# A change to a kernel

A Trainium2 kernel in Tile for eight cores. Each change is traced through the code before it is run; then its result is given, and at the end why.

## The inputs

From the reference program:

~~~python
D_MODEL = 1024
BATCH = 1
SEQ = 256
DEPTH = 2
HEAD_DIM = 64
ROPE_THETA = 10000.0
NORM_EPS = 1e-6
N_BRANCH = 4
BRANCH_W = 4 * HEAD_DIM
A_HEADS = 4
A_BLOCK = 256
A_TOPK = 3
B_HEADS = 4
B_CMP_LEN = 32
B_CMP_STRIDE = 16
B_CMP_HIDDEN = 256
B_SLC_LEN = 64
B_SLC_TOPN = 16
B_WINDOW = 512
C_HEADS = 4
D_HEADS = 4
D_PATTERNS = ((128, 1), (512, 4), (2048, 16))
GATHER_QBLOCK = 32
DENSE_QBLOCK = 128
IN_SIZES = (
    BRANCH_W, BRANCH_W, BRANCH_W, BRANCH_W,
    BRANCH_W, 6 * HEAD_DIM, BRANCH_W, 3 * B_HEADS,
    3 * BRANCH_W, BRANCH_W,
    3 * len(D_PATTERNS) * D_HEADS * HEAD_DIM, BRANCH_W,
    N_BRANCH * D_MODEL,
)
IN_WIDTH = sum(IN_SIZES)
kernel_name = 'hybrid_moba_nsa_stickbreak_dilated'
_drawn_inputs = setup_float32
def setup_float32(seed: int = 0) -> dict:
    key = jax.random.key(0)
    ks = jax.random.split(key, 9)
    f32 = jnp.float32
    x = jax.random.normal(ks[0], (BATCH, SEQ, D_MODEL), f32)
    norm_w = 1.0 + 0.02 * jax.random.normal(ks[1], (DEPTH, D_MODEL), f32)
    w_in = jax.random.normal(ks[2], (DEPTH, D_MODEL, IN_WIDTH), f32) * D_MODEL ** -0.5
    nsa_cmp_pos = 0.02 * jax.random.normal(ks[3], (DEPTH, 2, B_CMP_LEN, HEAD_DIM), f32)
    nsa_cmp_w1 = jax.random.normal(ks[4], (DEPTH, 2, B_CMP_LEN * HEAD_DIM, B_CMP_HIDDEN), f32) * (B_CMP_LEN * HEAD_DIM) ** -0.5
    nsa_cmp_w2 = jax.random.normal(ks[5], (DEPTH, 2, B_CMP_HIDDEN, HEAD_DIM), f32) * B_CMP_HIDDEN ** -0.5
    w_up = jax.random.normal(ks[6], (DEPTH, N_BRANCH, BRANCH_W, D_MODEL), f32) * BRANCH_W ** -0.5
    w_out = jax.random.normal(ks[7], (DEPTH, D_MODEL, D_MODEL), f32) * D_MODEL ** -0.5
    final_norm_w = 1.0 + 0.02 * jax.random.normal(ks[8], (D_MODEL,), f32)
    return {'x': x, 'norm_w': norm_w, 'w_in': w_in, 'nsa_cmp_pos': nsa_cmp_pos,
            'nsa_cmp_w1': nsa_cmp_w1, 'nsa_cmp_w2': nsa_cmp_w2, 'w_up': w_up,
            'w_out': w_out, 'final_norm_w': final_norm_w}
def setup_float32(seed=0):
    import zlib
    import numpy as np
    out = dict(_drawn_inputs(seed))
    spreads = {}
    factors = {'norm_w': 4.807, 'nsa_cmp_pos': 8.0, 'final_norm_w': 2.994}
    for name, (base, spread) in spreads.items():
        noise = np.random.default_rng([zlib.crc32(name.encode()), seed]).standard_normal(out[name].shape)
        drawn = base * np.exp(spread * noise) if base else spread * noise
        out[name] = __import__('jax').numpy.asarray(drawn.astype(out[name].dtype))
    for name, factor in factors.items():
        out[name] = (out[name] * factor).astype(out[name].dtype)
    return out
def setup_inputs():
    return {k: jnp.asarray(v).astype(jnp.bfloat16) for k, v in setup_float32(0).items()}
~~~

## The kernel

This version passes the check below.

~~~python
import numpy as np
import ml_dtypes
import concourse.bass as bass
from concourse import mybir
AX = ("core_a", "core_b", "hbm")
BF = mybir.dt.bfloat16
F32 = mybir.dt.float32
HF = mybir.dt.float16
ALU = mybir.AluOpType
ACTF = mybir.ActivationFunctionType
X = mybir.AxisListType.X
XY = mybir.AxisListType.XY
NEG = -1e30
EPS = 1e-6
def input_shard_spec():
    return {
        "w_up": (None, None, None, AX),
        "w_out": (None, None, AX),
        "final_norm_w": (AX,),
    }
def _bf_consts():
    q = np.arange(128)[:, None]
    k = np.arange(128)[None, :]
    ident = np.eye(128, dtype=np.float32)
    rot = np.zeros((128, 128), np.float32)
    for h in range(2):
        for d in range(32):
            rot[h * 64 + d + 32, h * 64 + d] = -1.0
            rot[h * 64 + d, h * 64 + d + 32] = 1.0
    neg = lambda ok: np.where(ok, 0.0, NEG).astype(np.float32)
    causal = k <= q
    masks = [
        neg(causal),
        neg(k >= q),
        neg(causal & ((q - k) % 4 == 0)),
        neg((q - k) % 4 == 0),
        neg(causal & ((q - k) % 16 == 0)),
        neg((q - k) % 16 == 0),
        neg(k < q),
    ]
    j = np.arange(128)[:, None]
    upper = (j >= k).astype(np.float32)
    ones = np.ones((128, 128), np.float32)
    kk = np.arange(128)[:, None]
    qq = np.arange(128)[None, :]
    nm = np.where(kk < qq, -1.0, 0.0).astype(np.float32)
    return np.concatenate([ident, rot, *masks, upper, ones, nm, -ones, nm], axis=1).astype(ml_dtypes.bfloat16)
def _rope_consts():
    half = 32
    inv = (np.float32(10000.0) ** (-np.arange(half, dtype=np.float32) / np.float32(half))).astype(np.float32)
    ang = np.arange(256, dtype=np.float32)[None, :] * inv[np.arange(128) % 32][:, None]
    return np.concatenate([np.cos(ang), np.sin(ang)], axis=1).astype(np.float16)
def _f32_consts():
    starts = np.arange(15) * 16
    tok = np.arange(256).reshape(2, 128).T
    vis = (starts[None, None, :] + 31) <= tok[:, :, None]
    add = np.where(vis, 0.0, NEG).astype(np.float32).reshape(128, 30)
    v01 = vis.astype(np.float32).reshape(128, 30)
    ident = np.eye(128, dtype=np.float32)
    ones = np.ones((128, 128), np.float32)
    return np.concatenate([add, v01, ident, ones, 2.0 * ident], axis=1).astype(np.float32)
def _flags():
    lo = (np.arange(128) < 64).astype(np.float32)
    hi = 1.0 - lo
    z = np.zeros(128, np.float32)
    o = np.ones(128, np.float32)
    t0 = [o, o, hi, z, z, z, lo, o]
    t1 = [hi, hi, o, o, 0.125 * lo, lo, z, z]
    return np.stack([np.stack(t0, 1), np.stack(t1, 1)], 0).reshape(256, 8).astype(np.float32)
T_GROUPS = [
    ((0, 64), 1932), ((1024, 64), 2956),
    ((256, 64), 2188), ((1408, 0), 3724),
    ((1024, 64), 3212), ((1536, 0), 3468),
    ((1280, 0), 3980), ((1344, 0), 4236),
]
N_GROUPS = [
    ((512, 64), 2444), ((1472, 0), 4492), ((1600, 0), 4748), ((1600, 0), 5004),
    ((768, 64), 2700), ((1664, 64), 5260),
]
def kernel(tc, ins, outs):
    nc = tc.nc
    out = outs[0]
    G8 = [list(range(8))]
    pid = nc.partition_id()
    typ = nc.snap(pid % 2)
    cb = nc.inline_tensor(_bf_consts(), name="cb_tab")
    cf = nc.inline_tensor(_f32_consts(), name="cf_tab")
    cg = nc.inline_tensor(_flags(), name="cg_tab")
    cr = nc.inline_tensor(_rope_consts(), name="cr_tab")
    w_in, nw, pos, w1, w2 = (ins[k] for k in ("w_in", "norm_w", "nsa_cmp_pos", "nsa_cmp_w1", "nsa_cmp_w2"))
    w_up, w_out, fnw, xin = ins["w_up"], ins["w_out"], ins["final_norm_w"], ins["x"]
    from contextlib import ExitStack
    ET = mybir.EngineType
    with ExitStack() as st:
        cp = st.enter_context(tc.sbuf_pool(name="cp", bufs=1))
        wp = st.enter_context(tc.sbuf_pool(name="wp", bufs=1))
        ap = st.enter_context(tc.sbuf_pool(name="ap", bufs=2))
        aq = st.enter_context(tc.sbuf_pool(name="aq", bufs=1))
        pa = st.enter_context(tc.psum_pool(name="pa", bufs=8))
        st.enter_context(tc.manual_schedule(engines={ET.PE, ET.DVE, ET.Activation, ET.SP}))
        def psum(shape, dt=F32):
            return pa.tile(shape, dt, name="a", tag="a")
        xn = cp.tile([128, 2, 1024], BF, name="xn")
        for t in range(2):
            nc.sync.dma_start(out=xn[:, t, :], in_=xin[0, t * 128:t * 128 + 128, :])
        warm = cp.tile([128, 8], F32, name="warm")
        nc.gpsimd.memset(warm[:], 0.0)
        nc.scalar.activation(warm[:], warm[:], ACTF.Tanh)
        onest = cp.tile([128, 128], BF, name="onest")
        nc.gpsimd.memset(onest[:], 1.0)
        ones = onest[:]
        pw = psum([128, 128])
        for _ in range(43):
            nc.tensor.matmul(pw[:], ones, ones, start=True, stop=True)
        spid = nc.sync.partition_id()
        s_t = nc.sync.snap(spid % 2)
        s_i = nc.sync.snap(spid // 2)
        s_i64 = nc.sync.snap(s_i * 64)
        s_it = nc.sync.snap(s_i64 * s_t)
        v_i8 = nc.vector.snap((nc.vector.partition_id() // 2) * 8)
        def off(g):
            (b0, s0), b1 = g
            e = s_t * (b1 - b0) + b0
            if s0 == 64:
                return e + s_i64
            return e + s_it
        FL = cp.tile([128, 8], F32, name="FL")
        nc.sync.dma_start(out=FL[:], in_=cg[bass.ds(s_t * 128, 128), :])
        CS = cp.tile([128, 2, 256], HF, name="CS")
        nc.scalar.dma_start(out=CS[:].rearrange("p a b -> p (a b)"), in_=cr[:, :])
        CB = cp.tile([128, 256], BF, name="CB")
        nc.scalar.dma_start(out=CB[:], in_=cb[:, 0:256])
        NW = cp.tile([128, 8], BF, name="NW")
        nc.scalar.dma_start(out=NW[:], in_=nw[0, :].rearrange("(k p) -> p k", p=128))
        WT, WN, WM, W1, W2, WU, WO, PE_T = [], [], [], [], [], [], [], []
        for l in range(2):
            WT.append([wp.tile([128, 8, 128], BF, name=f"WT{l}{n}") for n in range(4)])
            WN.append(wp.tile([128, 8, 400], BF, name=f"WN{l}"))
            W1.append(wp.tile([128, 8, 256], BF, name=f"W1{l}"))
            PE_T.append(wp.tile([128, 8], BF, name=f"PE{l}"))
            W2.append(wp.tile([128, 2, 2, 64], BF, name=f"W2{l}"))
            WM.append([wp.tile([128, 8, 128], BF, name=f"WM{l}{b}") for b in range(4)])
            WU.append(wp.tile([128, 4, 2, 128], BF, name=f"WU{l}"))
            WO.append(wp.tile([128, 8, 128], BF, name=f"WO{l}"))
        def gate_on(tile_el, src_el):
            if src_el is not None:
                nc.gpsimd.tensor_copy(tile_el, src_el)
        def load_T(l, n, after=None):
            gate_on(WT[l][n][0:1, 0, 0:128:64], after)
            for h in range(2):
                nc.sync.dma_start(out=WT[l][n][:, :, h * 64:h * 64 + 64],
                                  in_=w_in[l, :, bass.ds(off(T_GROUPS[2 * n + h]), 64)].rearrange("(k p) c -> p k c", p=128))
        def load_W1(l, after=None):
            for kv in range(2):
                gate_on(W1[l][kv * 64:kv * 64 + 1, 0, 0:2], None if after is None else after[kv * 64:kv * 64 + 1, 0, 0:2])
            for kv in range(2):
                nc.sync.dma_start(out=PE_T[l][kv * 64:kv * 64 + 64, :], in_=pos[l, kv, bass.ds(s_i * 8, 8), :].rearrange("s d -> d s"))
            for kv in range(2):
                nc.sync.dma_start(out=W1[l][kv * 64:kv * 64 + 64, :, :], in_=w1[l, kv, bass.ds(s_i * 512, 512), :].rearrange("(s d) h -> d s h", d=64))
        def load_N(l, gs, after=None):
            t = WN[l]
            gate_on(t[0:1, 0, gs[0] * 64:gs[0] * 64 + 2], after)
            for n in gs:
                nc.sync.dma_start(out=t[:, :, n * 64:n * 64 + 64], in_=w_in[l, :, bass.ds(off(N_GROUPS[n]), 64)].rearrange("(k p) c -> p k c", p=128))
            if 4 in gs:
                nc.sync.dma_start(out=t[:, :, 384:393], in_=w_in[l, :, bass.ds(s_i + 1920, 9)].rearrange("(k p) c -> p k c", p=128))
        def load_W2(l, after=None):
            gate_on(W2[l][0:1, 0, 0, 0:2], after)
            for kv in range(2):
                nc.sync.dma_start(out=W2[l][:, kv, :, :], in_=w2[l, kv, :, :].rearrange("(h p) d -> p h d", p=128))
        def load_M(l, after=None):
            gate_on(WM[l][0][0:1, 0, 0:2], after)
            for b in range(4):
                nc.sync.dma_start(out=WM[l][b][:], in_=w_in[l, :, bass.ds(spid * 128 + (5516 + b * 1024), 128)].rearrange("(k p) c -> p k c", p=128))
        def load_U(l):
            for b in range(4):
                h0 = (b % 2) * 64
                nc.sync.dma_start(out=WU[l][h0:h0 + 64, :, b // 2, :], in_=w_up[l, b, :, :].rearrange("(i p) c -> p i c", p=64))
        def load_O(l, after=None):
            gate_on(WO[l][0:1, 0, 0:2], after)
            nc.sync.dma_start(out=WO[l][:], in_=w_out[l, :, :].rearrange("(k p) c -> p k c", p=128))
        load_T(0, 3)
        load_W1(0)
        load_T(0, 0)
        load_T(0, 1)
        CM = cp.tile([128, 8 * 128], BF, name="CM")
        nc.sync.dma_start(out=CM[:], in_=cb[:, 256:10 * 128])
        load_T(0, 2)
        load_N(0, (4, 5, 0, 1, 2, 3))
        load_W2(0)
        CF = cp.tile([128, 60 + 384], F32, name="CF")
        nc.sync.dma_start(out=CF[:], in_=cf[:, :])
        xsl = cp.tile([128, 2, 128], BF, name="xsl")
        nc.sync.dma_start(out=xsl[:], in_=xin[0, :, bass.ds(spid * 128, 128)].rearrange("(t p) d -> p t d", p=128))
        load_M(0)
        load_U(0)
        NW1 = cp.tile([128, 1], BF, name="NW1")
        nc.sync.dma_start(out=NW1[:], in_=nw[1, bass.ds(spid * 128, 128)].unsqueeze(1))
        FNW = cp.tile([128, 128], BF, name="FNW")
        nc.sync.dma_start(out=FNW[:], in_=fnw[:].partition_broadcast(128))
        nw1h = cp.tile([128, 1], F32, name="nw1h")
        nc.gpsimd.tensor_scalar(nw1h[:], NW1[:], 0.5, None, ALU.mult)
        ident = CB[:, 0:128]
        rot = CB[:, 128:256]
        mk = lambda n: CM[:, n * 128:n * 128 + 128]
        upper = mk(7)
        nmt = cp.tile([128, 384], BF, name="nmt")
        nc.gpsimd.memset(nmt[:, 128:256], -1.0)
        for c in (0, 2):
            nc.gpsimd.tensor_scalar(nmt[:, c * 128:c * 128 + 128], upper, -1.0, None, ALU.add)
        nmask = nmt[:]
        addm = CF[:, 0:30]
        vis01 = CF[:, 30:60]
        identf = CF[:, 60:188]
        onesf = CF[:, 188:316]
        ident2 = CF[:, 316:444]
        QZ = []
        for n in range(4):
            z = cp.tile([128, 256], HF, name=f"QZ{n}")
            nc.gpsimd.memset(z[:], 0.0)
            QZ.append(z)
        Vn = []
        T3 = []
        for l in range(2):
            v = cp.tile([128, 2, 4, 65], HF, name=f"Vn{l}")
            nc.gpsimd.memset(v[:], 1.0)
            Vn.append(v)
            v = cp.tile([128, 272], HF, name=f"T3{l}")
            nc.gpsimd.memset(v[:], 0.0)
            T3.append(v)
        vcx = cp.tile([15, 65], HF, name="vcx")
        nc.gpsimd.memset(vcx[:], 1.0)
        eps4 = cp.tile([128, 1], F32, name="eps4")
        nc.gpsimd.memset(eps4[:], 4.0 * EPS)
        mhalf = cp.tile([128, 2], F32, name="mhalf")
        nc.gpsimd.memset(mhalf[:], -0.5)
        def rms_rstd(ss, n, sc, eps):
            v = cp.tile([128, 2], F32, name=f"var{n}")
            if eps is None:
                nc.vector.tensor_scalar(v[:], ss[:], sc, EPS, ALU.mult, ALU.add)
            else:
                nc.vector.tensor_add(v[:], ss[:], eps[:])
            r = cp.tile([128, 2], F32, name=f"rstd{n}")
            nc.gpsimd.tensor_tensor(r[:], v[:], mhalf[:], ALU.pow)
            h = cp.tile([128, 2], F32, name=f"rstdh{n}")
            nc.gpsimd.tensor_scalar(h[:], r[:], 0.5, None, ALU.mult)
            return r, h
        def bcast_diag(r, n, dt=F32):
            dgs = []
            for t in range(2):
                dg = cp.tile([128, 128], dt, name=f"dgb{n}{t}")
                nc.vector.tensor_scalar(dg[:], ident if dt == HF else identf, r[:, t:t + 1], None, ALU.mult)
                dgs.append(dg)
            return dgs
        def bcast_mm(dgs, n):
            b = cp.tile([128, 256], F32, name=f"rb{n}")
            p = psum([128, 256])
            for t in range(2):
                nc.tensor.matmul(p[:, t * 128:t * 128 + 128], ones if dgs[t].dtype == HF else onesf, dgs[t][:], start=(t == 0), stop=(t == 1))
            nc.scalar.copy(b[:], p[:])
            return b
        ident16 = cp.tile([128, 128], HF, name="ident16")
        nc.gpsimd.tensor_copy(ident16[:], ident)
        ident16 = ident16[:]
        XT = cp.tile([128, 8, 260], HF, name="XT0")
        ss0 = cp.tile([128, 2], F32, name="ss0")
        for t in range(2):
            junk = aq.tile([128, 1024], BF, name="junk")
            nc.scalar.activation(junk[:], xn[:, t, :], ACTF.Square, accum_out=ss0[:, t:t + 1])
        r0, r0h = rms_rstd(ss0, 0, 1.0 / 1024.0, None)
        r0q = cp.tile([128, 2], F32, name="r0q")
        nc.gpsimd.tensor_mul(r0q[:], r0[:], r0[:])
        eps1 = cp.tile([128, 2], F32, name="eps1")
        nc.gpsimd.tensor_scalar(eps1[:], r0q[:], EPS, None, ALU.mult)
        NWf = cp.tile([128, 8], F32, name="NWf")
        nc.vector.tensor_copy(NWf[:], NW[:])
        xh = cp.tile([128, 2, 1024], HF, name="xh")
        for t in range(2):
            nc.vector.tensor_scalar(xh[:, t, :], xn[:, t, :], r0[:, t:t + 1], None, ALU.mult)
        CT = cp.tile([128, 4, 2, 256], HF, name="CT")
        def build_ct(n):
            nc.vector.tensor_scalar(CT[:, n, 0, :], CS[:, 0, :], FL[:, n:n + 1], FL[:, 4 + n:5 + n], ALU.mult, ALU.add)
            nc.vector.tensor_scalar(CT[:, n, 1, :], CS[:, 1, :], FL[:, n:n + 1], None, ALU.mult)
        for k in range(8):
            pt = psum([128, 256], HF)
            for t in range(2):
                nc.tensor.transpose(pt[:, t * 128:t * 128 + 128], xh[:, t, k * 128:k * 128 + 128], ident16)
            if k % 2 == 0:
                nc.vector.tensor_scalar(XT[:, k, 0:256], pt[:], NWf[:, k:k + 1], None, ALU.mult)
            else:
                nc.scalar.activation(XT[:, k, 0:256], pt[:], ACTF.Copy, scale=NWf[:, k:k + 1])
        for n in (3, 0, 1, 2):
            build_ct(n)
        xres = cp.tile([128, 256], F32, name="xres0")
        def filler(n, rhs=None):
            p = psum([128, 512])
            r = CM[:, 0:512] if rhs is None else rhs
            for _ in range(n):
                nc.tensor.matmul(p[:, 0:r.shape[-1]], ident, r, start=True, stop=True)
        def allgather(dst, src, stream=None):
            with tc.collective(replica_groups=G8, shared_outs=[dst[:]], sems=1, stream=stream) as cc:
                (recv,) = cc.sems
                inc = cc.remote_dma_broadcast_einops(dst[:], src[:], remote_sem=recv, repeat="R p f -> S p R f")
                cc.wait_inc(recv, inc, acquire=[dst[:]])
        for l in range(2):
            if l == 0:
                rsc, rsch, rb = [1.0, 1.0], [0.5, 0.5], None
            else:
                rstd, rstdh = rms_rstd(ss, 1, None, eps1)
                rsc, rsch = [rstd[:, t:t + 1] for t in range(2)], [rstdh[:, t:t + 1] for t in range(2)]
            pT, CSs = {}, {}
            def proj_T(n):
                pT[n] = psum([128, 256])
                for k in range(8):
                    nc.tensor.matmul(pT[n][:], WT[l][n][:, k, :], XT[:, k, 0:256], start=(k == 0), stop=(k == 7))
                cs = ap.tile([128, 2, 256], HF, name="cs")
                nc.vector.tensor_mul(cs[:], pT[n][:].unsqueeze(1).to_broadcast([128, 2, 256]), CT[:, n, :, :])
                CSs[n] = cs
            def evac(dst, src, cols):
                if l == 0:
                    nc.scalar.copy(dst, src)
                else:
                    nc.vector.tensor_mul(dst, src, cols)
            TT = [None] * 4
            def rope(n):
                cs = CSs[n]
                pr = psum([128, 256])
                nc.tensor.matmul(pr[:], ident, cs[:, 0, :], start=True, stop=False)
                nc.tensor.matmul(pr[:], rot, cs[:, 1, :], start=False, stop=True)
                if n % 2 == 0:
                    evac(QZ[n][0:64, :], pr[0:64, :], rb and rb[0:64, :])
                    evac(QZ[n + 1][64:128, :], pr[64:128, :], rb and rb[64:128, :])
                else:
                    tt = T3[l] if n == 3 else ap.tile([128, 256], HF, name="TT1")
                    evac(tt[:, 0:256], pr[:], rb and rb[:])
                    TT[n] = tt
            gr = ap.tile([128, 2, 137], F32, name="gr")
            V = Vn[l]
            def proj_NG(t):
                pg = psum([128, 137])
                for k in range(8):
                    nc.tensor.matmul(pg[:], XT[:, k, t * 128:t * 128 + 128], WN[l][:, k, 256:393], start=(k == 0), stop=(k == 7))
                return pg
            def proj_NV(t, ks=(0, 8), pv=None):
                if pv is None:
                    pv = psum([128, 256])
                for k in range(*ks):
                    nc.tensor.matmul(pv[:], XT[:, k, t * 128:t * 128 + 128], WN[l][:, k, 0:256], start=(k == 0), stop=(k == 7))
                return pv
            ge = ap.tile([128, 2, 137], F32, name="ge")
            sil = ap.tile([128, 2, 128], F32, name="sil")
            gs = ap.tile([128, 2, 9], F32, name="gs")
            def v_ev(t, pn):
                nc.scalar.activation(V[:, t, :, 0:64], pn[:].rearrange("p (u d) -> p u d", u=4), ACTF.Copy, scale=rsc[t])
            def e_ev(t, pn):
                nc.scalar.activation(ge[:, t, :], pn[:], ACTF.Tanh, scale=rsch[t])
            def g_ev(t, pn):
                nc.vector.tensor_scalar(gr[:, t, :], pn[:], rsch[t], None, ALU.mult)
            def gate(t, s=True):
                if s:
                    nc.vector.tensor_scalar(gs[:, t, :], ge[:, t, 128:137], 1.0, 0.5, ALU.add, ALU.mult)
                nc.vector.scalar_tensor_tensor(sil[:, t, :], ge[:, t, 0:128], 1.0, gr[:, t, 0:128], ALU.add, ALU.mult)
            if l == 1:
                dgb = bcast_diag(rstd, 1, HF)
            proj_T(3)
            proj_T(0)
            if l == 1:
                rb = bcast_mm(dgb, 1)
            rope(3)
            blk = aq.tile([128, 8, 15], HF, name="blk")
            nc.vector.tensor_tensor(
                blk[:], T3[l][:, bass.ds(v_i8, 240)].rearrange("p (n s) -> p s n", s=16)[:, 0:8, :],
                PE_T[l][:].unsqueeze(2).to_broadcast([128, 8, 15]), ALU.add)
            proj_T(1)
            hp = aq.tile([128, 60], HF, name="hp")
            for kv in range(2):
                a0 = kv * 64
                ph = psum([128, 2, 15])
                for h in range(2):
                    for s in range(8):
                        nc.tensor.matmul(ph[:, h, :], W1[l][a0:a0 + 64, s, h * 128:h * 128 + 128], blk[a0:a0 + 64, s, :], start=(s == 0), stop=(s == 7))
                nc.scalar.copy(hp[:, kv * 30:kv * 30 + 30], ph[:].rearrange("p b c -> p (b c)"))
            HG = aq.tile([128, 8, 60], HF, name="HG")
            allgather(HG, hp, "mlp")
            rope(0)
            rope(1)
            proj_T(2)
            if l == 0:
                filler(2)
            if l == 1:
                load_N(1, (0, 1, 2, 3), hp[0:1, 0:2])
                load_M(1)
                load_U(1)
            pay = ap.tile([128, 256], HF, name="pay")
            sig = aq.tile([128, 4, 256], F32, name="sig")
            def merge_mm(b, ks=(0, 8), pm=None):
                if pm is None:
                    pm = psum([128, 256])
                for k in range(*ks):
                    nc.tensor.matmul(pm[:], WM[l][b][:, k, :], XT[:, k, 0:256], start=(k == 0), stop=(k == 7))
                return pm
            def merge_ev(b, pm):
                if l == 0:
                    mm = pm
                else:
                    mm = ap.tile([128, 256], F32, name="mm")
                    nc.vector.tensor_mul(mm[:], pm[:], rb[:])
                nc.scalar.activation(sig[:, b, :], mm[:], ACTF.Tanh, scale=0.5)
            def merge(bs):
                for b in bs:
                    merge_ev(b, merge_mm(b))
            def sm_score(q, k, mask):
                dm, om = mask
                s = psum([128, 384])
                nc.tensor.matmul(s[:, 0:128], q[:, 0:128], k[:, 0:128], start=True, stop=False)
                nc.tensor.matmul(s[:, 0:128], ident, dm, start=False, stop=True)
                nc.tensor.matmul(s[:, 128:384], q[:, 128:256], k[:, 0:256], start=True, stop=False)
                if om is not None:
                    nc.tensor.matmul(s[:, 128:256], ident, om, start=False, stop=False)
                nc.tensor.matmul(s[:, 256:384], ident, dm, start=False, stop=True)
                return s
            def diag(m, name, eng):
                d = ap.tile([128, 128], BF, name=name)
                eng.tensor_scalar(d[:], ident, m, -1.0, ALU.mult, ALU.mult)
                return d
            def sm_st(units, masks, u):
                q, k = units[u]
                dm, om = masks[u]
                p = psum([128, 384])
                nc.tensor.matmul(p[:, 0:256], k[:, 0:128], q[:, 0:256], start=True, stop=False)
                nc.tensor.matmul(p[:, 256:384], k[:, 128:256], q[:, 128:256], start=False, stop=False)
                nc.tensor.matmul(p[:, 0:128], dm, ident, start=False, stop=False)
                if om is not None:
                    nc.tensor.matmul(p[:, 128:256], om, ident, start=False, stop=False)
                nc.tensor.matmul(p[:, 256:384], dm, ident, start=False, stop=False)
                return p
            def sm_dg(p, dgs, du):
                nc.tensor.matmul(p[:, 0:128], ones, dgs[0, du][:], start=False, stop=False)
                nc.tensor.matmul(p[:, 128:256], ones, dgs[1, du][:], start=False, stop=False)
                nc.tensor.matmul(p[:, 256:384], ones, dgs[1, du][:], start=False, stop=True)
            def sm_exp(p, u):
                e = ap.tile([128, 384], HF, name=f"pt{u}")
                nc.scalar.activation(e[:], p[:], ACTF.Exp, scale=0.125)
                return e
            def finish(N, qbs=(0, 1)):
                pt = psum([128, len(qbs) * 128], HF)
                for qb in qbs:
                    nc.tensor.transpose(pt[:, (qb - qbs[0]) * 128:(qb - qbs[0]) * 128 + 128], N[:, qb, :], ident16)
                nc.scalar.copy(pay[:, qbs[0] * 128:qbs[0] * 128 + len(qbs) * 128], pt[:])
            with tc.If(typ < 1) as cmp:
                units = [(QZ[0], TT[1]), (QZ[1], TT[1]), (QZ[1], QZ[3])]
                masks = [(mk(0), None)] * 3
                m = ap.tile([128, 3, 2], F32, name="mx")
                dgs = {}
                def umax(u, qb):
                    nc.vector.tensor_reduce(m[:, u, qb:qb + 1], ss_[u][:, qb * 128:128 + qb * 256], X, ALU.max)
                def udg(u, qb, eng):
                    dgs[qb, u] = diag(m[:, u, qb:qb + 1], f"dg{qb}{u}", eng)
                ss_ = [sm_score(*units[u], masks[u]) for u in range(2)]
                for qb in range(2):
                    umax(0, qb)
                for qb in range(2):
                    udg(0, qb, nc.gpsimd)
                rope(2)
                ps = [sm_st(units, masks, u) for u in range(2)]
                pg = [None, None]
                if l == 1:
                    pg[0] = proj_NG(0)
                ss_.append(sm_score(*units[2], masks[2]))
                ps.append(sm_st(units, masks, 2))
                if l == 0:
                    filler(3)
                for qb in range(2):
                    umax(1, qb)
                for qb in range(2):
                    udg(1, qb, nc.gpsimd)
                hx = ap.tile([128, 60], F32, name="hx")
                h2 = ap.tile([128, 60], F32, name="h2")
                hg = ap.tile([128, 2, 2, 15], HF, name="hg")
                umax(2, 0)
                nc.vector.tensor_reduce(hx[:], HG[:, 0::2, :].rearrange("p r c -> p c r"), X, ALU.add)
                nc.vector.tensor_mul(h2[:], hx[:], hx[:])
                umax(2, 1)
                nc.vector.tensor_scalar(h2[:], h2[:], 0.044715, 1.0, ALU.mult, ALU.add)
                udg(2, 0, nc.vector)
                nc.vector.tensor_mul(h2[:], h2[:], hx[:])
                udg(2, 1, nc.vector)
                pts = [None] * 3
                pk = psum([128, 128])
                kc = ap.tile([64, 15], HF, name="kc")
                def cmp_kv():
                    for h in range(2):
                        nc.tensor.matmul(pk[0:64, 0:15], W2[l][:, 0, h, :], hg[:, 0, h, :], start=(h == 0), stop=(h == 1))
                    for h in range(2):
                        nc.tensor.matmul(pk[0:15, 64:128], hg[:, 1, h, :], W2[l][:, 1, h, :], start=(h == 0), stop=(h == 1))
                    nc.vector.tensor_scalar(kc[:], pk[0:64, 0:15], 0.5, None, ALU.mult)
                    nc.vector.tensor_scalar(vcx[:, 0:64], pk[0:15, 64:128], 0.5, None, ALU.mult)
                if l == 1:
                    e_ev(0, pg[0])
                for u in range(2):
                    sm_dg(ps[u], dgs, u)
                    pts[u] = sm_exp(ps[u], u)
                nc.scalar.activation(h2[:], h2[:], ACTF.Tanh, scale=0.7978845608028654)
                nc.vector.scalar_tensor_tensor(hg[:].rearrange("p a b c -> p (a b c)"), h2[:], 1.0, hx[:], ALU.add, ALU.mult)
                if l == 0:
                    pg[0] = proj_NG(0)
                    e_ev(0, pg[0])
                else:
                    pg[1] = proj_NG(1)
                sm_dg(ps[2], dgs, 2)
                pts[2] = sm_exp(ps[2], 2)
                if l == 0:
                    pg[1] = proj_NG(1)
                e_ev(1, pg[1])
                pv = proj_NV(0, (0, 4))
                cmp_kv()
                for t in range(2):
                    g_ev(t, pg[t])
                    gate(t)
                proj_NV(0, (4, 8), pv)
                v_ev(0, pv)
                psc = psum([128, 2, 15])
                for qb in range(2):
                    nc.tensor.matmul(psc[:, qb, :], QZ[2][0:64, qb * 128:qb * 128 + 128], kc[:], start=True, stop=True)
                sc = ap.tile([128, 2, 15], F32, name="sc")
                nc.vector.tensor_tensor(sc[:].rearrange("p a b -> p (a b)"), psc[:].rearrange("p a b -> p (a b)"), addm, ALU.add)
                mc = ap.tile([128, 2], F32, name="mc")
                nc.vector.tensor_reduce(mc[:], sc[:], X, ALU.max)
                nc.vector.tensor_tensor(sc[:], sc[:], mc[:].unsqueeze(2).to_broadcast([128, 2, 15]), ALU.subtract)
                nc.scalar.activation(sc[:], sc[:], ACTF.Exp, scale=0.125)
                pct = ap.tile([15, 256], HF, name="pct")
                pcb = ap.tile([128, 2, 15], HF, name="pcb")
                w = ap.tile([128, 2, 3], F32, name="wr")
                wc = ap.tile([128, 2], F32, name="wc")
                tm = ap.tile([128, 2, 3, 64], F32, name="tm")
                os_ = ap.tile([128, 2, 64], F32, name="os")
                oc = ap.tile([128, 2, 64], F32, name="oc")
                N = ap.tile([128, 2, 128], HF, name="N")
                pos_ = [None, None]
                def po_mm(qb):
                    po = pos_[qb] = psum([128, 195])
                    for u in range(3):
                        o = po[:, u * 65:u * 65 + 65]
                        nc.tensor.matmul(o, pts[u][:, qb * 128:qb * 128 + 128], V[:, 0, u, :], start=True, stop=(qb == 0))
                        if qb == 1:
                            nc.tensor.matmul(o, pts[u][:, 256:384], V[:, 1, u, :], start=False, stop=True)
                def po_w(qb):
                    po = pos_[qb]
                    nc.vector.reciprocal(w[:, qb, :], po[:, 64::65])
                    nc.vector.tensor_mul(w[:, qb, 1:3], w[:, qb, 1:3], gs[:, qb, 4:9:4])
                def po_ev(qb):
                    po = pos_[qb]
                    nc.vector.tensor_mul(tm[:, qb, :, :], po[:].rearrange("p (u d) -> p u d", u=3)[:, :, 0:64], w[:, qb, :].unsqueeze(2).to_broadcast([128, 3, 64]))
                    nc.gpsimd.tensor_mul(N[:, qb, 0:64], tm[:, qb, 0, :], sil[:, qb, 0:64])
                    nc.vector.tensor_add(os_[:, qb, :], tm[:, qb, 1, :], tm[:, qb, 2, :])
                pv = proj_NV(1, (0, 4))
                po_mm(0)
                proj_NV(1, (4, 8), pv)
                v_ev(1, pv)
                po_w(0)
                nc.vector.tensor_mul(pcb[:].rearrange("p a b -> p (a b)"), sc[:].rearrange("p a b -> p (a b)"), vis01)
                po_ev(0)
                pm0 = merge_mm(0, (0, 4))
                ppt = psum([128, 256], HF)
                for qb in range(2):
                    nc.tensor.transpose(ppt[0:15, qb * 128:qb * 128 + 128], pcb[:, qb, :], ident16)
                nc.vector.tensor_copy(pct[:], ppt[0:15, :])
                po_mm(1)
                nc.vector.reciprocal(w[:, 1, :], pos_[1][:, 64::65])
                merge_mm(0, (4, 7), pm0)
                poc = psum([128, 2, 65])
                for qb in range(2):
                    nc.tensor.matmul(poc[:, qb, :], pct[:, qb * 128:qb * 128 + 128], vcx[:], start=True, stop=True)
                merge_mm(0, (7, 8), pm0)
                nc.vector.tensor_scalar(wc[:], poc[:, :, 64], 1e-30, None, ALU.max)
                nc.vector.tensor_mul(w[:, 1, 1:3], w[:, 1, 1:3], gs[:, 1, 4:9:4])
                nc.vector.reciprocal(wc[:], wc[:])
                nc.vector.tensor_mul(tm[:, 1, :, :], pos_[1][:].rearrange("p (u d) -> p u d", u=3)[:, :, 0:64], w[:, 1, :].unsqueeze(2).to_broadcast([128, 3, 64]))
                nc.gpsimd.tensor_mul(N[:, 1, 0:64], tm[:, 1, 0, :], sil[:, 1, 0:64])
                nc.vector.tensor_mul(wc[:], wc[:], gs[:, :, 0])
                for qb in range(2):
                    nc.scalar.activation(oc[:, qb, :], poc[:, qb, 0:64], ACTF.Copy, scale=wc[:, qb:qb + 1])
                nc.vector.tensor_add(os_[:, 1, :], tm[:, 1, 1, :], tm[:, 1, 2, :])
                nc.vector.tensor_add(os_[:], os_[:], oc[:])
                nc.vector.tensor_mul(N[:, :, 64:128], os_[:], sil[:, :, 64:128])
                pm1 = merge_mm(1)
                if l == 1:
                    pm2 = merge_mm(2, (0, 4))
                finish(N)
                merge_ev(0, pm0)
                merge_ev(1, pm1)
                if l == 1:
                    merge_mm(2, (4, 8), pm2)
                else:
                    pm2 = merge_mm(2)
                merge_ev(2, pm2)
                merge([3])
            with cmp.Else():
                pz = psum([128, 384])
                q, k = QZ[0], TT[1]
                nc.tensor.matmul(pz[:, 0:256], k[:, 0:128], q[:, 0:256], start=True, stop=False)
                nc.tensor.matmul(pz[:, 256:384], k[:, 128:256], q[:, 128:256], start=False, stop=True)
                units = [(QZ[1], TT[1]), (QZ[2], TT[3]), (QZ[3], TT[3])]
                masks = [(mk(0), mk(1)), (mk(2), mk(3)), (mk(4), mk(5))]
                m = ap.tile([128, 2, 3], F32, name="mj")
                def jmax(u):
                    for qb in range(2):
                        nc.vector.tensor_reduce(m[:, qb, u:u + 1], ss_[u][:, qb * 128:128 + qb * 256], X, ALU.max)
                ss_ = [sm_score(*units[0], masks[0])]
                jmax(0)
                rope(2)
                sp = aq.tile([128, 384], F32, name="sp")
                nc.scalar.activation(sp[:], pz[:], ACTF.Softplus)
                nc.scalar.activation(warm[:], warm[:], ACTF.Tanh)
                ps = [sm_st(units, masks, 0)]
                if l == 1:
                    pg = proj_NG(0)
                    e_ev(0, pg)
                for u in (1, 2):
                    ss_.append(sm_score(*units[u], masks[u]))
                Lf = aq.tile([128, 384], F32, name="Lf")
                Lh = aq.tile([128, 384], HF, name="Lh")
                Ll = aq.tile([128, 384], HF, name="Ll")
                jmax(1)
                jmax(2)
                mm2 = ap.tile([128, 2], F32, name="mj2")
                nc.vector.tensor_reduce(mm2[:], m[:], X, ALU.max)
                dgs = {(qb, 0): diag(mm2[:, qb:qb + 1], f"dg{qb}0", nc.vector) for qb in range(2)}
                nc.vector.tensor_mul(Lf[:], sp[:], nmask)
                nc.scalar.copy(Lh[:], Lf[:])
                nc.vector.tensor_sub(Ll[:], Lf[:], Lh[:])
                for u in (1, 2):
                    ps.append(sm_st(units, masks, u))
                if l == 0:
                    filler(4)
                if l == 0:
                    pg = proj_NG(0)
                    e_ev(0, pg)
                g_ev(0, pg)
                pv = proj_NV(0)
                v_ev(0, pv)
                gate(0, False)
                pts = []
                for u in range(3):
                    sm_dg(ps[u], dgs, 0)
                    pts.append(sm_exp(ps[u], u))
                nc.tensor.matmul(pz[:, 0:128], mk(6), ident, start=False, stop=False, skip_group_check=True)
                nc.tensor.matmul(pz[:, 256:384], mk(6), ident, start=False, stop=False, skip_group_check=True)
                for n, L in enumerate((Lh, Ll)):
                    nc.tensor.matmul(pz[:, 0:384], upper, L[:], start=False, stop=False, skip_group_check=True)
                    nc.tensor.matmul(pz[:, 128:256], ones, L[:, 256:384], start=False, stop=(n == 1), skip_group_check=True)
                pc = aq.tile([128, 384], HF, name="pc")
                nc.scalar.activation(pc[:], pz[:], ACTF.Exp)
                pg = proj_NG(1)
                e_ev(1, pg)
                g_ev(1, pg)
                pv = proj_NV(1)
                v_ev(1, pv)
                gate(1, False)
                pm0 = merge_mm(0)
                po = psum([128, 2, 130])
                for qb in range(2):
                    nc.tensor.matmul(po[:, qb, 0:64], pc[:, qb * 128:qb * 128 + 128], V[:, 0, 0, 0:64], start=True, stop=(qb == 0))
                    if qb == 1:
                        nc.tensor.matmul(po[:, qb, 0:64], pc[:, 256:384], V[:, 1, 0, 0:64], start=False, stop=True)
                    o = po[:, qb, 65:130]
                    for u in range(3):
                        nc.tensor.matmul(o, pts[u][:, qb * 128:qb * 128 + 128], V[:, 0, u + 1, :], start=(u == 0), stop=(qb == 0 and u == 2))
                        if qb == 1:
                            nc.tensor.matmul(o, pts[u][:, 256:384], V[:, 1, u + 1, :], start=False, stop=(u == 2))
                w = ap.tile([128, 2], F32, name="wr1")
                nc.vector.reciprocal(w[:], po[:, :, 129])
                N = ap.tile([128, 2, 128], HF, name="N")
                nc.vector.tensor_mul(N[:, :, 0:64], po[:, :, 0:64], sil[:, :, 0:64])
                for qb in range(2):
                    nc.vector.scalar_tensor_tensor(N[:, qb, 64:128], po[:, qb, 65:129], w[:, qb:qb + 1], sil[:, qb, 64:128], ALU.mult, ALU.mult)
                finish(N)
                pm1 = merge_mm(1)
                merge_ev(0, pm0)
                merge_ev(1, pm1)
                merge([2, 3])
            if l == 0:
                dgb0 = bcast_diag(r0, 0)
            WD = aq.tile([128, 8, 256], HF, name="WD")
            allgather(WD, pay)
            load_O(l, pay[0:1, 0:2])
            if l == 0:
                load_W1(1)
            gu = aq.tile([128, 4, 256], HF, name="gu")
            ga = aq.tile([128, 2, 256], HF, name="ga")
            for c in range(2):
                pus = [psum([128, 256]) for _ in range(2)]
                for i in range(4):
                    for bb in range(2):
                        nc.tensor.matmul(pus[bb][:], WU[l][bb * 64:bb * 64 + 64, i, c, :], WD[bb * 64:bb * 64 + 64, 2 * i + c, :], start=(i == 0), stop=(i == 3))
                for bb in range(2):
                    nc.vector.scalar_tensor_tensor(gu[:, 2 * c + bb, :], sig[:, 2 * c + bb, :], 1.0, pus[bb][:], ALU.add, ALU.mult)
                eng = nc.gpsimd if c == 0 else nc.vector
                eng.tensor_add(ga[:, c, :], gu[:, 2 * c, :], gu[:, 2 * c + 1, :])
            yb = ap.tile([128, 256], HF, name="yb")
            nc.vector.tensor_add(yb[:], ga[:, 0, :], ga[:, 1, :])
            if l == 0:
                pt = psum([128, 256], BF)
                for t in range(2):
                    nc.tensor.transpose(pt[:, t * 128:t * 128 + 128], xsl[:, t, :], ident)
                nc.scalar.copy(xres[:], pt[:])
                r0b = bcast_mm(dgb0, 0)
                rnw = cp.tile([128, 256], F32, name="rnw")
                nc.gpsimd.tensor_scalar(rnw[:], r0b[:], nw1h[:, 0:1], None, ALU.mult)
                filler(3)
            if l == 1:
                filler(3)
            filler(14 if l == 0 else 8, yb[:])
            if l == 0:
                px = psum([128, 256])
                nc.tensor.matmul(px[:], ident2, xres[:], start=True, stop=False)
            else:
                pfs = []
                for t in range(2):
                    pf = psum([128, 128])
                    nc.tensor.matmul(pf[:], xres[:, t * 128:t * 128 + 128], ident2, start=True, stop=False)
                    pfs.append(pf)
            Y = aq.tile([128, 8, 256], HF, name="Y")
            allgather(Y, yb)
            if l == 0:
                load_T(1, 3, yb[0:1, 0:2])
                load_T(1, 0)
                for k in range(8):
                    nc.tensor.matmul(px[:], WO[l][:, k, :], Y[:, k, :], start=False, stop=(k == 7))
                sq = aq.tile([128, 256], BF, name="sq")
                nc.scalar.activation(sq[:], px[:], ACTF.Square, scale=1.0 / 64.0)
                pay3 = aq.tile([128, 260], HF, name="pay3")
                nc.vector.tensor_mul(pay3[:, 0:256], px[:], rnw[:])
                filler(2)
                pss = psum([128, 2])
                for t in range(2):
                    nc.tensor.matmul(pss[:, t:t + 1], sq[:, t * 128:t * 128 + 128], ones[:, 0:1], start=True, stop=True)
                ps3 = ap.tile([128, 2], F32, name="ps3")
                nc.vector.tensor_mul(ps3[:], pss[:], r0q[:])
                nc.vector.tensor_copy(pay3[:, 256:258], ps3[:])
                nc.vector.tensor_tensor(pay3[:, 258:260], ps3[:], pay3[:, 256:258], ALU.subtract)
                nx = cp.tile([128, 256], F32, name="xres1")
                nc.vector.tensor_scalar(nx[:], px[:], 0.5, None, ALU.mult)
                xres = nx
                XT = cp.tile([128, 8, 260], HF, name="XT1")
                allgather(XT, pay3)
                load_T(1, 1, pay3[0:1, 0:2])
                load_T(1, 2)
                load_N(1, (4, 5))
                load_W2(1)
                filler(15, pay3[:, 0:256])
                ss = cp.tile([128, 2], F32, name="ss1")
                nc.vector.tensor_reduce(ss[:], XT[:, :, 256:260].rearrange("p r (h t) -> p t r h", h=2), XY, ALU.add)
            else:
                pay4 = aq.tile([128, 260], BF, name="pay4")
                junk = aq.tile([128, 1024], BF, name="junk")
                ssf = ap.tile([128, 2], F32, name="ssf")
                for t in range(2):
                    pf = pfs[t]
                    for k in range(8):
                        nc.tensor.matmul(pf[:], Y[:, k, t * 128:t * 128 + 128], WO[l][:, k, :], start=False, stop=(k == 7))
                    nc.scalar.activation(junk[:, 0:128], pf[:], ACTF.Square, accum_out=ssf[:, t:t + 1])
                    nc.vector.tensor_mul(pay4[:, t * 128:t * 128 + 128], pf[:], FNW[:])
                nc.vector.tensor_copy(pay4[:, 256:258], ssf[:])
                nc.vector.tensor_tensor(pay4[:, 258:260], ssf[:], pay4[:, 256:258], ALU.subtract)
                nc.scalar.activation(warm[:], warm[:], ACTF.Sqrt)
                FO = cp.tile([128, 8, 260], BF, name="FO")
                allgather(FO, pay4)
                s2 = cp.tile([128, 2], F32, name="s2")
                nc.vector.tensor_reduce(s2[:], FO[:, :, 256:260].rearrange("p r (h t) -> p t r h", h=2), XY, ALU.add)
                v2 = cp.tile([128, 2], F32, name="v2")
                nc.scalar.activation(v2[:], s2[:], ACTF.Sqrt, bias=eps4[:], scale=1.0 / 1024.0)
                r2 = cp.tile([128, 2], F32, name="r2")
                nc.vector.reciprocal(r2[:], v2[:])
                ob = cp.tile([128, 2, 8, 128], BF, name="ob")
                nc.vector.tensor_scalar(ob[:, 0, 0:4, :], FO[:, 0:4, 0:128], r2[:, 0:1], None, ALU.mult)
                nc.sync.dma_start(out=out[0, 0:128, 0:512], in_=ob[:, 0, 0:4, :].rearrange("p r d -> p (r d)"))
                nc.scalar.activation(ob[:, 0, 4:8, :], FO[:, 4:8, 0:128], ACTF.Copy, scale=r2[:, 0:1])
                nc.vector.tensor_scalar(ob[:, 1, :, :], FO[:, :, 128:256], r2[:, 1:2], None, ALU.mult)
                nc.scalar.dma_start(out=out[0, 0:128, 512:1024], in_=ob[:, 0, 4:8, :].rearrange("p r d -> p (r d)"))
                nc.sync.dma_start(out=out[0, 128:256, :], in_=ob[:, 1, :, :].rearrange("p r d -> p (r d)"))
~~~

## The check

Each version is built for the chip and then run in the instruction-level simulator with its race detector on. The run must end, and the outputs must be finite and agree with the reference within bounds. A version can fail by a data race, a semaphore race, a deadlock, NaN or inf, wrong values, a read of memory that it has not written, or a refusal by the build. The simulator fills memory that was never written with NaN and refuses most reads of bytes that still belong to an earlier tile. Tile gives a tile its slot at its first write; tiles of one tag take their slots in the order in which the code first writes them, while other ready work may be reordered; a deadlock over slots is found when the kernel is built. The race detector takes semaphore waits and drains, with what follows from them, as order. Queue order serves between TensorE's matmuls and transposes, except in the row-tile case below; on another engine it does not order a compute instruction's write after an earlier compute instruction's read, whatever the distance. It also counts as data races, when nothing orders them, two engines on one PSUM bank and 32-partition quadrant, reads included; two matmuls from different row tiles of one tiling mode into one bank and quadrant; and two Pool instructions in which different Q7 cores both read or both write the same 16 partitions, the cores being counted from each operand's start partition. A wait on an engine's compute instruction covers its earlier compute instructions. Most reads of SBUF or PSUM bytes last written under another tensor's name are refused, padding included.

## Change 1, to the kernel above

~~~diff
--- before.py
+++ after.py
@@ -464,8 +464,6 @@
                 rope(2)
                 ps = [sm_st(units, masks, u) for u in range(2)]
                 pg = [None, None]
-                if l == 1:
-                    pg[0] = proj_NG(0)
                 ss_.append(sm_score(*units[2], masks[2]))
                 ps.append(sm_st(units, masks, 2))
                 if l == 0:
@@ -496,6 +494,7 @@
                     nc.vector.tensor_scalar(kc[:], pk[0:64, 0:15], 0.5, None, ALU.mult)
                     nc.vector.tensor_scalar(vcx[:, 0:64], pk[0:15, 64:128], 0.5, None, ALU.mult)
                 if l == 1:
+                    pg[0] = proj_NG(0)
                     e_ev(0, pg[0])
                 for u in range(2):
                     sm_dg(ps[u], dgs, u)
@@ -534,7 +533,6 @@
                 wc = ap.tile([128, 2], F32, name="wc")
                 tm = ap.tile([128, 2, 3, 64], F32, name="tm")
                 os_ = ap.tile([128, 2, 64], F32, name="os")
-                oc = ap.tile([128, 2, 64], F32, name="oc")
                 N = ap.tile([128, 2, 128], HF, name="N")
                 pos_ = [None, None]
                 def po_mm(qb):
@@ -552,7 +550,6 @@
                     po = pos_[qb]
                     nc.vector.tensor_mul(tm[:, qb, :, :], po[:].rearrange("p (u d) -> p u d", u=3)[:, :, 0:64], w[:, qb, :].unsqueeze(2).to_broadcast([128, 3, 64]))
                     nc.gpsimd.tensor_mul(N[:, qb, 0:64], tm[:, qb, 0, :], sil[:, qb, 0:64])
-                    nc.vector.tensor_add(os_[:, qb, :], tm[:, qb, 1, :], tm[:, qb, 2, :])
                 pv = proj_NV(1, (0, 4))
                 po_mm(0)
                 proj_NV(1, (4, 8), pv)
@@ -565,23 +562,21 @@
                 for qb in range(2):
                     nc.tensor.transpose(ppt[0:15, qb * 128:qb * 128 + 128], pcb[:, qb, :], ident16)
                 nc.vector.tensor_copy(pct[:], ppt[0:15, :])
+                nc.vector.tensor_add(os_[:, 0, :], tm[:, 0, 1, :], tm[:, 0, 2, :])
                 po_mm(1)
-                nc.vector.reciprocal(w[:, 1, :], pos_[1][:, 64::65])
-                merge_mm(0, (4, 7), pm0)
+                po_w(1)
+                merge_mm(0, (4, 6), pm0)
                 poc = psum([128, 2, 65])
                 for qb in range(2):
                     nc.tensor.matmul(poc[:, qb, :], pct[:, qb * 128:qb * 128 + 128], vcx[:], start=True, stop=True)
-                merge_mm(0, (7, 8), pm0)
+                merge_mm(0, (6, 8), pm0)
+                po_ev(1)
                 nc.vector.tensor_scalar(wc[:], poc[:, :, 64], 1e-30, None, ALU.max)
-                nc.vector.tensor_mul(w[:, 1, 1:3], w[:, 1, 1:3], gs[:, 1, 4:9:4])
+                nc.vector.tensor_add(os_[:, 1, :], tm[:, 1, 1, :], tm[:, 1, 2, :])
                 nc.vector.reciprocal(wc[:], wc[:])
-                nc.vector.tensor_mul(tm[:, 1, :, :], pos_[1][:].rearrange("p (u d) -> p u d", u=3)[:, :, 0:64], w[:, 1, :].unsqueeze(2).to_broadcast([128, 3, 64]))
-                nc.gpsimd.tensor_mul(N[:, 1, 0:64], tm[:, 1, 0, :], sil[:, 1, 0:64])
                 nc.vector.tensor_mul(wc[:], wc[:], gs[:, :, 0])
                 for qb in range(2):
-                    nc.scalar.activation(oc[:, qb, :], poc[:, qb, 0:64], ACTF.Copy, scale=wc[:, qb:qb + 1])
-                nc.vector.tensor_add(os_[:, 1, :], tm[:, 1, 1, :], tm[:, 1, 2, :])
-                nc.vector.tensor_add(os_[:], os_[:], oc[:])
+                    nc.vector.scalar_tensor_tensor(os_[:, qb, :], poc[:, qb, 0:64], wc[:, qb:qb + 1], os_[:, qb, :], ALU.mult, ALU.add)
                 nc.vector.tensor_mul(N[:, :, 64:128], os_[:], sil[:, :, 64:128])
                 pm1 = merge_mm(1)
                 if l == 1:
@@ -735,10 +730,7 @@
                 pss = psum([128, 2])
                 for t in range(2):
                     nc.tensor.matmul(pss[:, t:t + 1], sq[:, t * 128:t * 128 + 128], ones[:, 0:1], start=True, stop=True)
-                ps3 = ap.tile([128, 2], F32, name="ps3")
-                nc.vector.tensor_mul(ps3[:], pss[:], r0q[:])
-                nc.vector.tensor_copy(pay3[:, 256:258], ps3[:])
-                nc.vector.tensor_tensor(pay3[:, 258:260], ps3[:], pay3[:, 256:258], ALU.subtract)
+                nc.vector.tensor_mul(pay3[:, 256:260].bitcast(F32), pss[:], r0q[:])
                 nx = cp.tile([128, 256], F32, name="xres1")
                 nc.vector.tensor_scalar(nx[:], px[:], 0.5, None, ALU.mult)
                 xres = nx
@@ -750,24 +742,22 @@
                 load_W2(1)
                 filler(15, pay3[:, 0:256])
                 ss = cp.tile([128, 2], F32, name="ss1")
-                nc.vector.tensor_reduce(ss[:], XT[:, :, 256:260].rearrange("p r (h t) -> p t r h", h=2), XY, ALU.add)
+                nc.vector.tensor_reduce(ss[:], XT[:, :, 256:260].bitcast(F32).rearrange("p r t -> p t r"), X, ALU.add)
             else:
                 pay4 = aq.tile([128, 260], BF, name="pay4")
                 junk = aq.tile([128, 1024], BF, name="junk")
-                ssf = ap.tile([128, 2], F32, name="ssf")
+                ssf = pay4[:, 256:260].bitcast(F32)
                 for t in range(2):
                     pf = pfs[t]
                     for k in range(8):
                         nc.tensor.matmul(pf[:], Y[:, k, t * 128:t * 128 + 128], WO[l][:, k, :], start=False, stop=(k == 7))
+                    nc.vector.tensor_mul(pay4[:, t * 128:t * 128 + 128], pf[:], FNW[:])
                     nc.scalar.activation(junk[:, 0:128], pf[:], ACTF.Square, accum_out=ssf[:, t:t + 1])
-                    nc.vector.tensor_mul(pay4[:, t * 128:t * 128 + 128], pf[:], FNW[:])
-                nc.vector.tensor_copy(pay4[:, 256:258], ssf[:])
-                nc.vector.tensor_tensor(pay4[:, 258:260], ssf[:], pay4[:, 256:258], ALU.subtract)
                 nc.scalar.activation(warm[:], warm[:], ACTF.Sqrt)
                 FO = cp.tile([128, 8, 260], BF, name="FO")
                 allgather(FO, pay4)
                 s2 = cp.tile([128, 2], F32, name="s2")
-                nc.vector.tensor_reduce(s2[:], FO[:, :, 256:260].rearrange("p r (h t) -> p t r h", h=2), XY, ALU.add)
+                nc.vector.tensor_reduce(s2[:], FO[:, :, 256:260].bitcast(F32).rearrange("p r t -> p t r"), X, ALU.add)
                 v2 = cp.tile([128, 2], F32, name="v2")
                 nc.scalar.activation(v2[:], s2[:], ACTF.Sqrt, bias=eps4[:], scale=1.0 / 1024.0)
                 r2 = cp.tile([128, 2], F32, name="r2")
~~~

### Trace

1. Hunks in order.
 (a) and (b): `pg[0] = proj_NG(0)` for l == 1 in the type-0 branch moves from after `sm_st` of units 0 and 1 to just before `e_ev(0, pg[0])`; this touches PSUM tag "a".
 (c): `oc` ([128,2,64] F32, pool ap) is dropped.
 (d): the `os_` add leaves `po_ev`.
 (e): `os_[:, 0]` is added after `pct`; `po_w(1)` and `po_ev(1)` replace inlined lines; the merge split goes from 4-7-8 to 4-6-8; two `scalar_tensor_tensor` instructions on DVE replace two ACT copies and an add.
 (f): `ps3` goes; DVE writes F32 into `pay3[:, 256:260].bitcast(F32)`.
 (g): the reduction of `XT` reads F32 through a bitcast over axis X.
 (h): `ssf` becomes a view of `pay4[:, 256:260]`; `tensor_mul` now precedes the Square; `FO` is reduced as F32.

2. Moved `proj_NG(0)`: can the slots of "a" deadlock? For l == 1 the first writes now run ss0, ss1, pr, ps0, ps1, ss2, ps2, pg0, pg1, pv(0), pk, psc, pv(1), po(0), pm0, ppt, po(1), poc, pm1, pm2, then the `finish` tile and the tile of `merge([3])`.
 With eight slots, pg1 can take the slot of ss0, whose last readers are `umax(0, qb)`, issued earlier.
 pv(0) can take that of ss1, read by `umax(1, qb)`, pk that of pr, evacuated in `rope(2)`, and psc that of ps0, ended by `sm_exp(ps[0], 0)`.
 pv(1) can take that of ps1, po(0) that of ss2, and pm0 that of ps2, ended by `sm_exp` of unit 2. ppt can take that of pg0, whose last reader is `g_ev(0, pg[0])`, placed before. po(1) can take that of pg1, poc that of pv(0), pm1 that of pk, pm2 that of psc, `finish` that of pv(1), and `merge([3])` that of po(0).
 Each release stands earlier in every engine's listed order, so no cycle forms.

3. Is `pg[0]` written before it is read in both layers? For l == 1 the matmuls now stand directly above `e_ev(0, pg[0])`. For l == 0, `pg[0] = proj_NG(0)` remains after the tanh of `h2`. PE then continues with `sm_dg`, whose diagonals come from Pool and DVE instructions issued earlier and not depending on pg0. ACT runs `e_ev` and then `sm_exp`, the same direction. No crossed wait appears.

4. Is an `os_` half missing? Trip qb = 0: `po_ev(0)` writes `tm[:, 0]`, and `os_[:, 0, :]` is summed after the `pct` copy. Trip qb = 1: `po_ev(1)` writes `tm[:, 1]`, and the explicit add writes `os_[:, 1, :]` before the fused instructions. Both halves are written exactly once before `os_` is read.

5. `po_w(1)`: the reciprocal fills `w[:, 1, :]` (3 values), then columns 1:3 are scaled by `gs[:, 1, 4:9:4]`, which are elements 4 and 8, two values. `gate(1)` wrote `gs[:, 1, :]` earlier. The arithmetic matches the removed inlined lines. Pool's `N[:, 1, 0:64]` multiply still follows the `tm` write as a tracked dependency, and all its operands start at partition 0, so the cores keep their own partitions.

6. Merge split: `pm0` receives k 0..3, 4..5, 6..7. k = 0 carries start and k = 7 stop, and each k appears once. Between them run ppt, po(1) and poc, which are other tiles, hence other banks, so no start clears `pm0`'s bits (the Trainium skill's PSUM page limits the clearing to one bank and the quadrants written).

7. Fused add: `scalar_tensor_tensor(os_[:, qb, :], poc[:, qb, 0:64], wc[:, qb:qb + 1], os_[:, qb, :], ALU.mult, ALU.add)` gives poc·wc + os, which equals the former oc + os.
 Only one tensor input lies in PSUM. Output and second input are the same F32 addresses; with two tensor inputs there is no 2-port mode to split the pattern. `wc` is written by DVE just before; the Vector page warns that a same-engine scalar read needs a semaphore, and Tile supplies it from the tracked read after write. ACT no longer touches poc's bank at all.

8. `pay3`: byte offset 256·2 = 512 is a multiple of 4, and the row is 520 bytes, 130 words. Four HF elements become two F32, matching `pss[:]` and `r0q[:]`, both [128, 2]. One input is PSUM, the other SBUF, and the output is SBUF. Columns 0:256 are written by the earlier `tensor_mul`, so all 520 bytes are written before the gather. `filler(15, pay3[:, 0:256])` stops short of the reinterpreted columns.

9. `XT` on receipt: the row pitch of 260 HF becomes 130 F32 and the slice starts at word 128, giving [128, 8, 2]. The rearrangement to p t r and axis X sum over the eight ranks, giving [128, 2]. Formerly h = 0 was the high part and h = 1 the remainder, both summed; now one F32 carries the value more exactly. Every other use of `XT` is `0:256` or a 128-wide slice within it, so no matmul reads raw words as halves.

10. Does the transport interpret the halves? The low 16 bits of an F32 read as fp16 have an all-ones exponent in about one pattern of 32, so among 256 words a core sends about 8 would look like NaN or inf. In BF16 the share is about one in 256. The gather has HF on both sides for XT and BF on both for FO, with no cast, so bytes move unchanged. Only the F32 views are then read arithmetically. The hazard exists only if the check inspects the payload of a DMA in its declared dtype, which the printed lines do not settle; it stays as the main doubt.

11. `ssf`: for t = 0 the accumulator writes word 128 of `pay4`, for t = 1 word 129. The row is again 520 bytes and the start 512. DVE writes columns 0:128 and 128:256, so ACT and DVE bytes are disjoint. On `pf`, DVE's read now precedes ACT's read of the same bank. The PSUM page counts read against read as a collision, and Tile's bank tracking serializes two engines on one tensor whichever comes first. Each `pf` has its own bank.

12. `FO` is read for columns 0:128 and 128:256 as BF and columns 256:260 as F32, under its own name, after `cc.wait_inc(..., acquire=[dst[:]])`. `s2` receives the eight-rank sum, and the later Sqrt scaling is unchanged.

13. Weighing: slots, accumulation groups, operand rules and values all close. The riskiest new access is the F32 word travelling in an HF or BF tile; `allgather(XT, pay3)` with equal dtypes, and the F32 view on both ends, closes it as to values. A non-finite pattern noticed in transit would be the first failure if any. The forecast is a pass.

Verdict before the run: it passes the check (chance of passing: 66 in 100).

### Result

The version produced NaN or inf.

~~~text
concourse.bass_interp.WorkerFailure: Worker process crashed during simulation: 2 (exit code 1), 3 (exit code 1), 4 (exit code 1), 5 (exit code 1)
Worker 2 raised bass_rust.NonfiniteError: pay3_1001 has 10 nan elements, 0.030048076923076924%
(The other workers' errors are in this exception's `raised`, and on stderr.)
~~~

## Trying a fix

Step 10 found this fault: `pay3_1001 has 10 nan elements` on worker 2 is its F32 word inspected as fp16, and 10 of 128 · 260 = 33280 elements is the printed 0.030048 %. `pay4` carries the same slip in BF. Payload and destination need F32 as declared dtype.

~~~diff
--- before.py
+++ after.py
@@ -725,5 +725,6 @@
                 sq = aq.tile([128, 256], BF, name="sq")
                 nc.scalar.activation(sq[:], px[:], ACTF.Square, scale=1.0 / 64.0)
-                pay3 = aq.tile([128, 260], HF, name="pay3")
+                pay3f = aq.tile([128, 130], F32, name="pay3")
+                pay3 = pay3f[:].bitcast(HF)
                 nc.vector.tensor_mul(pay3[:, 0:256], px[:], rnw[:])
                 filler(2)
@@ -731,10 +732,11 @@
                 for t in range(2):
                     nc.tensor.matmul(pss[:, t:t + 1], sq[:, t * 128:t * 128 + 128], ones[:, 0:1], start=True, stop=True)
-                nc.vector.tensor_mul(pay3[:, 256:260].bitcast(F32), pss[:], r0q[:])
+                nc.vector.tensor_mul(pay3f[:, 128:130], pss[:], r0q[:])
                 nx = cp.tile([128, 256], F32, name="xres1")
                 nc.vector.tensor_scalar(nx[:], px[:], 0.5, None, ALU.mult)
                 xres = nx
-                XT = cp.tile([128, 8, 260], HF, name="XT1")
-                allgather(XT, pay3)
+                XTf = cp.tile([128, 8, 130], F32, name="XT1")
+                allgather(XTf, pay3f)
+                XT = XTf[:].bitcast(HF)
                 load_T(1, 1, pay3[0:1, 0:2])
                 load_T(1, 2)
@@ -743,9 +745,10 @@
                 filler(15, pay3[:, 0:256])
                 ss = cp.tile([128, 2], F32, name="ss1")
-                nc.vector.tensor_reduce(ss[:], XT[:, :, 256:260].bitcast(F32).rearrange("p r t -> p t r"), X, ALU.add)
+                nc.vector.tensor_reduce(ss[:], XTf[:, :, 128:130].rearrange("p r t -> p t r"), X, ALU.add)
             else:
-                pay4 = aq.tile([128, 260], BF, name="pay4")
+                pay4f = aq.tile([128, 130], F32, name="pay4")
+                pay4 = pay4f[:].bitcast(BF)
                 junk = aq.tile([128, 1024], BF, name="junk")
-                ssf = pay4[:, 256:260].bitcast(F32)
+                ssf = pay4f[:, 128:130]
                 for t in range(2):
                     pf = pfs[t]
@@ -755,8 +758,9 @@
                     nc.scalar.activation(junk[:, 0:128], pf[:], ACTF.Square, accum_out=ssf[:, t:t + 1])
                 nc.scalar.activation(warm[:], warm[:], ACTF.Sqrt)
-                FO = cp.tile([128, 8, 260], BF, name="FO")
-                allgather(FO, pay4)
+                FOf = cp.tile([128, 8, 130], F32, name="FO")
+                allgather(FOf, pay4f)
+                FO = FOf[:].bitcast(BF)
                 s2 = cp.tile([128, 2], F32, name="s2")
-                nc.vector.tensor_reduce(s2[:], FO[:, :, 256:260].bitcast(F32).rearrange("p r t -> p t r"), X, ALU.add)
+                nc.vector.tensor_reduce(s2[:], FOf[:, :, 128:130].rearrange("p r t -> p t r"), X, ALU.add)
                 v2 = cp.tile([128, 2], F32, name="v2")
                 nc.scalar.activation(v2[:], s2[:], ACTF.Sqrt, bias=eps4[:], scale=1.0 / 1024.0)
~~~

An F32 word is non-finite only if its top eight exponent bits are all ones. With a finite fp16 or bf16 value in the high half that cannot happen, so packed data and sums all pass inspection as F32. Rows stay 520 bytes, so space and the gathered bytes are unchanged. The new risks are the narrowing `bitcast` of whole tiles, never used before in this kernel, and an F32 operand in the broadcast. Chance of passing: 84 in 100.

The patched version passed the check.

The run confirms that F32 declarations satisfy the check; it does not separate the `pay3` and `pay4` hunks, and the patched version was not run on a chip. The patch only quiets the check: the gathers carry the same bytes as before. It gives up no part of the change. The run does not show that both payload and destination must be declared F32, since only the two together were tried.

## Why change 1 failed

The rule, which the message shows at `pay3` and the patched run bears out, is that an element non-finite in the dtype under which the gather reads its source stops the run. Before the change the head and remainder were genuine 16-bit numbers, summed over `h=2`. Only the checker objects, and a chip would meet no fault here: source and destination of the gather share one dtype, no cast is asked for, and the F32 view reads the same bytes.

The trace in hindsight. Step 10 reached the mechanism, counted it rightly per core, then left it as a doubt that "the printed lines do not settle". The assumption not tested was that a payload merely moved would not be judged by its declared dtype, though `pay3` was passed whole as `src[:]`. With about 8 expected hits on each of eight cores, a clean run was very improbable once such an inspection exists.

Step 13 then closed it "as to values", which answers whether the sum is right, not whether the tile reads as finite. The removed lines, a half plus a remainder half, were a hint that F32 words were kept out of the tile. The `pay4` case in steps 10 and 11 had the same exposure in BF, which the patched version removes by declaring that tile F32 too.

To carry over. When a change stores F32 words through a bitcast in a tile declared in a 16-bit dtype, check every consumer that takes the tile in its declared dtype, the gather's source included, and count the low words whose exponent bits would all be ones.
